# A change to a kernel

A Trainium2 kernel in Tile. Each change is traced through the code before it is run; then its result is given, and at the end why.

## The inputs

From the reference program:

~~~python
D_MODEL = 1024
BATCH = 1
SEQ = 1024
DEPTH = 1
D_MIX = D_MODEL
ATT_HEADS = 8
ATT_KV_HEADS = 2
ATT_HEAD_DIM = D_MIX // 16
ATT_WIDTH = ATT_HEADS * ATT_HEAD_DIM
ATT_KV_WIDTH = ATT_KV_HEADS * ATT_HEAD_DIM
WINDOW = 128
MLSTM_HEADS = 4
MLSTM_WIDTH = D_MIX - ATT_WIDTH
MLSTM_HEAD_DIM = MLSTM_WIDTH // MLSTM_HEADS
MLSTM_CHUNK = 64
QK_CONV_WIDTH = 4
IN_COLS = ATT_WIDTH + 2 * ATT_KV_WIDTH + 4 * MLSTM_WIDTH + 2 * MLSTM_HEADS
X_HEADS = 4
X_HEAD_DIM = D_MODEL // X_HEADS
MEM_LEN = 256
D_FF = 2816
FFN_CONV_WIDTH = 3
RMS_EPS = 1e-6
NEG_BIG = -1e30
kernel_name = 'hybrid_swa_mlstm_convffn_block'
_drawn_inputs = setup_inputs
def setup_inputs(seed: int = 0) -> dict:
    key = jax.random.key(seed)
    ks = jax.random.split(key, 22)
    f32 = jnp.float32
    def nrm(k, shape, scale):
        return jax.random.normal(k, shape, f32) * scale
    def gain(k, shape):
        return 1.0 + 0.02 * jax.random.normal(k, shape, f32)
    L = DEPTH
    f_bias = jnp.linspace(3.0, 6.0, MLSTM_HEADS, dtype=f32)
    return {
        'x': nrm(ks[0], (BATCH, SEQ, D_MODEL), 1.0),
        'mem': nrm(ks[1], (BATCH, MEM_LEN, D_MODEL), 1.0),
        'norm_mix_g': gain(ks[2], (L, D_MODEL)),
        'w_in': nrm(ks[3], (L, D_MODEL, IN_COLS), D_MODEL ** -0.5),
        'b_gate_if': jnp.concatenate(
            [nrm(ks[4], (L, MLSTM_HEADS), 0.1),
             f_bias[None] + nrm(ks[5], (L, MLSTM_HEADS), 0.1)], axis=-1),
        'conv_qk_w': nrm(ks[6], (L, QK_CONV_WIDTH, 2 * MLSTM_WIDTH), QK_CONV_WIDTH ** -0.5),
        'conv_qk_b': nrm(ks[7], (L, 2 * MLSTM_WIDTH), 0.02),
        'attn_sinks': nrm(ks[8], (L, ATT_HEADS), 0.5),
        'w_out': nrm(ks[9], (L, D_MIX, D_MODEL), D_MIX ** -0.5),
        'norm_xattn_g': gain(ks[10], (L, D_MODEL)),
        'norm_mem_g': gain(ks[11], (L, D_MODEL)),
        'wq_x': nrm(ks[12], (L, D_MODEL, X_HEADS * X_HEAD_DIM), D_MODEL ** -0.5),
        'wkv_x': nrm(ks[13], (L, D_MODEL, 2 * X_HEADS * X_HEAD_DIM), D_MODEL ** -0.5),
        'wo_x': nrm(ks[14], (L, X_HEADS * X_HEAD_DIM, D_MODEL), D_MODEL ** -0.5),
        'norm_ffn_g': gain(ks[15], (L, D_MODEL)),
        'w_up': nrm(ks[16], (L, D_MODEL, 2 * D_FF), D_MODEL ** -0.5),
        'conv_ffn_w': nrm(ks[17], (L, FFN_CONV_WIDTH, D_FF), FFN_CONV_WIDTH ** -0.5),
        'conv_ffn_b': nrm(ks[18], (L, D_FF), 0.02),
        'w_down': nrm(ks[19], (L, D_FF, D_MODEL), D_FF ** -0.5),
        'norm_final_g': gain(ks[20], (D_MODEL,)),
    }
def setup_inputs(seed=0):
    import zlib
    import numpy as np
    out = dict(_drawn_inputs(seed))
    spreads = {}
    factors = {'norm_mix_g': 7.131,
     'conv_qk_b': 42.356,
     'attn_sinks': 39.88,
     'norm_xattn_g': 8.0,
     'norm_mem_g': 8.0,
     'norm_ffn_g': 10.735,
     'conv_ffn_b': 30.078,
     'norm_final_g': 25.684}
    for name, (base, spread) in spreads.items():
        noise = np.random.default_rng([zlib.crc32(name.encode()), seed]).standard_normal(out[name].shape)
        drawn = base * np.exp(spread * noise) if base else spread * noise
        out[name] = jnp.asarray(drawn.astype(out[name].dtype))
    for name, factor in factors.items():
        out[name] = (out[name] * factor).astype(out[name].dtype)
    return out
~~~

## The kernel

This version passes the check below. Parts that the changes do not touch are left out, as marked.

~~~python
from contextlib import ExitStack
import concourse.bass as bass
import concourse.tile as tile
from concourse import mybir
from concourse.masks import make_identity
from concourse._compat import with_exitstack
F32 = mybir.dt.float32
F32R = mybir.dt.float32r
AF = mybir.ActivationFunctionType
ALU = mybir.AluOpType
AX = mybir.AxisListType
PSUM = bass.MemoryType.PSUM
DRAM = bass.MemoryType.DRAM
P = 128
S = 1024
D = 1024
KT = D // P
NB = S // P
HALF = 512
NM = 256
FF = 2816
NFF = FF // P
EPS = 1e-6
AH = 8
HD = 64
MH = 4
# ... lines 27 to 34 stand in the diff
    tc: tile.TileContext,
    x, mem, norm_mix_g, w_in, b_gate_if, conv_qk_w, conv_qk_b, attn_sinks,
    w_out, norm_xattn_g, norm_mem_g, wq_x, wkv_x, wo_x, norm_ffn_g, w_up,
# ... lines 38 to 44 stand in the diff
    scr = ctx.enter_context(tc.tile_pool(name="scr", bufs=1, space=DRAM))
    mm = ctx.enter_context(tc.tile_pool(name="mm", bufs=3, space=PSUM))
    sm = ctx.enter_context(tc.tile_pool(name="sm", bufs=5, space=PSUM))
    def slot(name, dt=F32, pool=None):
        return (pool or big).tile([P, SLOT], dt, tag="t", name=name)
    def full(name, dt=F32, pool=None):
        return slot(name, dt, pool)[:, :S]
    def ps_mm(name):
        return mm.tile([P, HALF], F32, tag="mm", name=name)
    def ps_sm(name):
        return sm.tile([P, HALF], F32, tag="sm", name=name)
    ident = const.tile([P, P], F32, name="ident")
    make_identity(nc, ident)
    ones = const.tile([P, P], F32, name="ones")
# ... lines 59 to 86 stand in the diff
        raw = wpool.tile([P, WSLOT], F32, tag="raw", name=f"raw{wi[0]}")
        hi = wpool.tile([P, WSLOT], F32R, tag="ws", name=f"whi{wi[0]}", bufs=6)
# ... lines 89 to 96 stand in the diff
        hi, lo = load_w([(lambda t: t.rearrange("p (k c) -> p k c", k=kn), src)], kn * n)
        return [t[:, :kn * n].rearrange("p (k c) -> p k c", k=kn) for t in (hi, lo)]
    def three(ps, whi, wlo, ahi, alo, first, last, wstat=True):
        if wstat:
            T.matmul(ps, lhsT=whi, rhs=ahi, start=first, stop=False)
            T.matmul(ps, lhsT=whi, rhs=alo, start=False, stop=False)
            T.matmul(ps, lhsT=wlo, rhs=ahi, start=False, stop=last)
        else:
# ... lines 105 to 111 stand in the diff
            nn = min(HALF, n - h0)
            ps = ps_mm(f"{name}_{h0}")
            ks = order or range(len(act))
            for k in ks:
# ... lines 116 to 121 stand in the diff
            A.copy(hi, ps)
            V.tensor_tensor(lo, ps, hi.bitcast(F32), op=ALU.subtract)
# ... lines 124 to 129 stand in the diff
        G.tensor_tensor(dst, dst, mhalf[:, 0:1].broadcast_to([P, n]) if n > NB else mhalf[:, :n], op=ALU.pow)
    x2d = x[0]
    xT_d = scr.tile([KT, P, S], F32, name="xT_d")
    x1_d = scr.tile([KT, P, S], F32, name="x1_d")
    gate_d = scr.tile([8, S], F32, name="gate_d")
    r1 = const.tile([P, NB], F32, name="r1")
    hT = [(full(f"hh{k}", F32R), full(f"hl{k}", F32R)) for k in range(KT)]
# ... lines 137 to 165 stand in the diff
            pr = ps_sm(f"p{name}{h0}")
            for i in range(4):
                dg = const.tile([P, P], F32, tag="dg", name=f"dg{name}{h0}_{i}", bufs=2)
                V.tensor_scalar(dg, ident, r[:, h0 * 4 + i:h0 * 4 + i + 1], None, op0=ALU.mult)
                T.matmul(pr[:, i * P:(i + 1) * P], lhsT=ones, rhs=dg, start=True, stop=True)
            V.tensor_copy(dst[:, h0 * HALF:(h0 + 1) * HALF], pr)
        return dst
    rbc = broadcast_r(r1, "rbc")
    win = w_in[0]
# ... lines 175 to 197 stand in the diff
        V.scalar_tensor_tensor(e, fg, -1.0, fg, op0=ALU.mult, op1=ALU.max)
        A.activation(e, e, AF.Exp, scale=-1.0)
        z = const.tile([P, NB, 4], F32, name="z")
        V.tensor_scalar(z, e, 2.0, None, op0=ALU.add)
        V.reciprocal(z, z)
        V.tensor_tensor(z, z, e, op=ALU.mult)
        z2 = const.tile([P, NB, 4], F32, name="z2")
        V.tensor_tensor(z2, z, z, op=ALU.mult)
# ... lines 206 to 209 left out
        V.scalar_tensor_tensor(pl, pl, 1.0, z, op0=ALU.add, op1=ALU.mult)
        V.tensor_scalar(fg, fg, 0.0, None, op0=ALU.min)
# ... lines 212 to 214 left out
        for dst, src in ((iT, lambda i: gat[:, i, 0:4]), (lfT, lambda i: fg[:, i, :])):
            for h0 in range(2):
                pg = ps_sm("pg")
# ... lines 218 to 221 left out
        V.tensor_tensor_scan(mrun, lfT, iT, 0.0, op0=ALU.add, op1=ALU.max)
# ... lines 223 to 226 left out
        V.tensor_tensor_scan(bcum, rst, lfT, 0.0, op0=ALU.mult, op1=ALU.add)
        gA = full("gA")[0:4, :]
        V.tensor_tensor(gA, bcum, mrun, op=ALU.subtract)
        G.dma_start(gate_d[0:4, :], gA)
        gB = full("gB")[0:4, :]
        V.tensor_tensor(gB, iT, bcum, op=ALU.subtract)
# ... lines 233 to 238 left out
        A.activation(gW, gW, AF.Exp)
        G.dma_start(gate_d[4:8, :], gW)
        A.activation(mrun, mrun, AF.Exp, scale=-1.0)
        tok = const.tile([P, 2, NB, 4], F32, name="tok")
        pg = ps_sm("pgt")
        for j, src in enumerate((gB, mrun)):
            for i in range(NB):
                o = j * 32 + i * 4
# ... lines 247 to 254 stand in the diff
                ci = s_ * 4 + h
                u = full(f"u{ci}")
                for ps, h0, nn in dense_T(w_cols(win, 768 + ci * P, P), hT, f"pmq{ci}"):
                    V.tensor_tensor(u[:, h0:h0 + nn], ps, rbc[:, h0:h0 + nn], op=ALU.mult)
                acc = full(f"acc{ci}")
                A.activation(acc, u, AF.Identity, scale=col(C_QK + 3 * 8 + ci), bias=col(B_QK + ci))
                for d in (1, 2, 3):
                    V.scalar_tensor_tensor(acc[:, d:], u[:, :S - d], col(C_QK + (3 - d) * 8 + ci), acc[:, d:],
                                           op0=ALU.mult, op1=ALU.add)
                A.activation(acc, acc, AF.Silu)
                qk.append(acc)
# ... lines 266 to 275 stand in the diff
                        sl = slice(i * P, (i + 1) * P)
                        for k in range(KT):
                            whi, wlo = parts[k // 4]
                            three(ps[:, 0:256], whi[:, k % 4, :], wlo[:, k % 4, :], hT[k][0][:, sl],
                                  hT[k][1][:, sl], k == 0, k == KT - 1, wstat=False)
                        for hh in (h, h + 1):
                            sp = ps[:, (hh - h) * P:(hh - h + 1) * P]
                            if which == 0:
# ... lines 284 to 290 left out
            W = abc.rearrange("p (c t) -> p c t", t=P)
# ... lines 292 to 299 left out
            for hf in range(2):
# ... lines 301 to 318 left out
                for ci in range(4):
                    c = hf * 4 + ci
                    sl = slice(c * P, (c + 1) * P)
                    cs = slice(ci * P, (ci + 1) * P)
# ... lines 323 to 335 left out
                        C = Cn
                    dn = ap.tile([P, 1], F32, tag="dn", name=f"dn{h}_{c}", bufs=4)
                    V.tensor_copy(dn, pn[:, 128:129])
                    V.scalar_tensor_tensor(dn, dn, -1.0, dn, op0=ALU.mult, op1=ALU.max)
                    V.tensor_tensor(dn, dn, tok[:, 1, c, h:h + 1], op=ALU.max)
                    V.reciprocal(dn, dn)
                    ho = ap.tile([P, P], F32, tag="ho", name=f"ho{h}_{c}", bufs=3)
# ... lines 343 to 351 stand in the diff
               allow_small_or_imprecise_dtypes=True)
        for h in range(AH):
            V.tensor_scalar(bias8[:, h, :], dist, -8.0 * 2.0 ** -(h + 1), None, op0=ALU.mult)
        G.affine_select(bias8, bias8, pattern=[[0, AH], [-1, 2 * P]], compare_op=ALU.is_ge,
                        fill=-8e30, base=P, channel_multiplier=1)
        G.affine_select(bias8, bias8, pattern=[[0, AH], [1, 2 * P]], compare_op=ALU.is_ge,
                        fill=-8e30, base=-1, channel_multiplier=-1)
        held, pos = None, [None]
        for j in range(4):
            srcq = [win[:, c:c + HD].rearrange("(k p) c -> p k c", p=P) for c in (HD * j, 256 + HD * j)]
# ... lines 362 to 371 stand in the diff
                lows = [0 if n else P for n in (n0, n0 + 1)]
                tag = f"{j}_{n0}"
                st = ap.tile([P, 24], F32, tag="st", name=f"st{tag}", bufs=4)
                mx, nm, sums, es, den, rd = [
                    st[:, 4 * q:4 * q + 4].rearrange("p (g b) -> p g b", g=2) for q in range(6)]
                sS = []
                for g in range(2):
                    gs = slice(g * HD, (g + 1) * HD)
                    pss = ps_sm(f"ps{tag}_{g}").rearrange("p (b c) -> p b c", b=2)
                    sg_ = ap.tile([P, HALF], F32, tag="w2", name=f"sS{tag}_{g}", bufs=8)
# ... lines 382 to 389 stand in the diff
                                               0.125, -1e30, ALU.add, ALU.max, mx[:, g, b_:b_ + 1])
                V.scalar_tensor_tensor(nm, mx, -1.0, nskj.unsqueeze(2).broadcast_to([P, 2, 2]),
                                       op0=ALU.mult, op1=ALU.min)
                V.tensor_tensor(es, nm, skj.unsqueeze(2).broadcast_to([P, 2, 2]), op=ALU.add)
                A.activation(es, es, AF.Exp)
                for g in range(2):
                    for b_ in range(2):
                        lo = lows[b_]
                        A.activation(sS[g][:, b_, lo:], sS[g][:, b_, lo:], AF.Exp, bias=nm[:, g, b_:b_ + 1],
                                     accum_out=sums[:, g, b_:b_ + 1])
# ... lines 400 to 402 left out
            def values(n0, got, j=j):
                lows, tag, rd, sS = got
                hf = n0 // 4
                if n0 % 4 == 0:
                    pos[0] = ps_sm(f"po{j}_{hf}")
                po = pos[0]
                for g in range(2):
                    gs = slice(g * HD, (g + 1) * HD)
                    pt = ps_sm(f"pt{tag}_{g}").rearrange("p (b k c) -> p b k c", b=2, k=2)
                    pT = ap.tile([P, HALF], F32, tag="w2", name=f"pT{tag}_{g}", bufs=8)
                    pT = pT.rearrange("p (b k c) -> p b k c", b=2, k=2)
                    for b_ in range(2):
                        lo = lows[b_]
# ... lines 416 to 419 left out
                    if lows[0]:
                        A.copy(pT[:, 0, 1, :], pt[:, 0, 1, :])
                        A.copy(pT[:, 1], pt[:, 1])
                    else:
                        A.copy(pT, pt)
                    for b_ in range(2):
                        n, k0 = n0 + b_, lows[b_] // P
                        for kc in range(k0, 2):
# ... lines 428 to 434 stand in the diff
                    held()
                held = lambda n0=n0, got=got, f=values: f(n0, got)
        held()
    ep = ctx.enter_context(tc.tile_pool(name="ep", bufs=6, reuse_waits="tile"))
    hm = [slot(f"hm{q}", F32R, ep)[:, :S].rearrange("p (k m) -> p k m", k=4) for q in range(4)]
    wkv = wkv_x[0]
    mn = []
    for i in range(2):
# ... lines 443 to 446 left out
        A.activation(sq, t, AF.Square, accum_out=rm)
        rstd_of(rm, rm)
        A.activation(t, t, AF.Copy, scale=rm)
        mn.append(t)
    for k in range(KT):
        pt = ps_sm(f"ptm{k}")
        for i in range(2):
# ... lines 454 to 464 stand in the diff
            sl = slice(h0, h0 + HALF)
            split_psum(src[:, sl], hi[:, sl], lo[:, sl], gain)
        return hi, lo
    def residual_in(dram, ct, name, pool=None):
        t = full(name, pool=pool)
        nc.sync.dma_start(t, dram[ct])
        return t
    def square_sum(acc, src, first):
        if first:
            A.activation(acc, src, AF.Square)
        else:
            t = full("sqt")
            w = src.shape[1]
            A.activation(t[:, :w], src, AF.Square)
            G.tensor_tensor(acc, acc, t[:, :w], op=ALU.add)
    def rstd_cols(acc, name):
        pr = ps_sm(f"pr_{name}")
        for i in range(NB):
            T.matmul(pr[:, i:i + 1], lhsT=acc[:, i * P:(i + 1) * P], rhs=ones[:, 0:1], start=True, stop=True)
        r = const.tile([P, NB], F32, name=f"r_{name}")
        V.tensor_copy(r, pr[:, 0:NB])
# ... lines 486 to 492 stand in the diff
    late = []
    for ct in range(KT):
        c0 = ct * P
        views = []
        for j in range(4):
            for s_, r0 in ((0, HD * j), (HD, 256 + HD * j)):
                views.append((lambda t, j=j, s_=s_: t[s_:s_ + HD, j * P:(j + 1) * P], wout[r0:r0 + HD, c0:c0 + P]))
# ... lines 500 to 503 left out
        x1 = residual_in(xT_d, ct, f"x1_{ct}")
        for ps, h0, nn in dense_T(w, cs_, f"py{ct}", order=order):
            sl = slice(h0, h0 + nn)
            V.tensor_tensor(x1[:, sl], ps, x1[:, sl], op=ALU.add)
            square_sum(sqx[:, sl], x1[:, sl], ct == 0)
        A.dma_start(x1_d[ct], x1)
        late.append((ct, x1))
# ... lines 511 to 521 stand in the diff
            split_psum(ps, kx[ct // 4][:, ct % 4, :], kx[2 + ct // 4][:, ct % 4, :])
    vx = [full(f"vx{q}", F32R) for q in range(4)]
    for hf in range(2):
        pss = [ps_mm(f"pvx{hf}_{m}") for m in range(2)]
        for kk in range(4):
            whi, wlo = w_cols(wkv, 1024 + hf * HALF, HALF, k0=2 * kk, kn=2)
            for m in range(2):
                for k in range(2):
                    kg = 2 * kk + k
                    three(pss[m], whi[:, k, :], wlo[:, k, :], hmk[kg][0][:, m * P:(m + 1) * P],
# ... lines 532 to 537 stand in the diff
        for h in range(XH):
            qx = []
            for s_ in range(2):
                ct = 2 * h + s_
                hi, lo = full(f"qxh{ct}", F32R), full(f"qxl{ct}", F32R)
# ... lines 543 to 549 stand in the diff
                st = xp.tile([P, 8], F32, tag="st", name=f"st{tag}", bufs=4)
                mx, nm, sums, rd = [st[:, 2 * q:2 * q + 2] for q in range(4)]
                sS = xp.tile([P, 2, NM], F32, tag="sS", name=f"sS{tag}", bufs=3)
                for ii in range(2):
                    sl = slice((i0 + ii) * P, (i0 + ii + 1) * P)
                    for s_ in range(2):
                        ct = 2 * h + s_
# ... lines 557 to 560 left out
                for ii in range(2):
                    A.activation(sS[:, ii, :], pss[:, ii, :], AF.Exp, bias=nm[:, ii:ii + 1],
                                 scale=rxs[:, i0 + ii:i0 + ii + 1], accum_out=sums[:, ii:ii + 1])
# ... lines 564 to 567 left out
            def values(i0, got, h=h, o2=o2):
                tag, sS = got
                hf = i0 // 4
# ... lines 571 to 573 left out
                pt = ps_sm(f"pt{tag}").rearrange("p (m i t) -> p m i t", m=2, i=2)
                for m in range(2):
                    for ii in range(2):
                        T.transpose(pt[:, m, ii, :], sS[:, ii, m * P:(m + 1) * P], ident)
                sl = slice((i0 % 4) * P, (i0 % 4 + 2) * P)
                split_psum(pt.rearrange("p m i t -> p m (i t)"), ath[:, :, sl], atl[:, :, sl])
                if i0 % 4 == 2:
                    for d in range(2):
                        po = ps_sm(f"pox{h}_{hf}_{d}")
# ... lines 583 to 589 stand in the diff
                    held()
# ... lines 591 to 597 stand in the diff
    for ct in range(KT):
        w = w_cols(wo_x[0], ct * P, P)
        xr = residual_in(x1_d, ct, f"x2_{ct}", ep if ct < 6 else None)
        for ps, h0, nn in dense_T(w, os_, f"pyx{ct}"):
            sl = slice(h0, h0 + nn)
            V.tensor_tensor(xr[:, sl], ps, xr[:, sl], op=ALU.add)
            square_sum(sqf[:, sl], xr[:, sl], ct == 0)
        x2.append(xr)
        late.append((ct, xr))
# ... lines 607 to 626 stand in the diff
            A.copy(hi[:, sl], acc[:, sl])
            V.tensor_tensor(lo[:, sl], acc[:, sl], hi[:, sl].bitcast(F32), op=ALU.subtract)
# ... lines 629 to 682 stand in the diff
        'norm_xattn_g', 'norm_mem_g', 'wq_x', 'wkv_x', 'wo_x', 'norm_ffn_g', 'w_up', 'conv_ffn_w',
        'conv_ffn_b', 'w_down', 'norm_final_g']
_OUTS = [((1, 1024, 1024), 'float32')]
def kernel(**inputs):
    import numpy as _np
    import concourse.bacc as _bacc
    import concourse.tile as _tile
# ... lines 690 to 693 left out
    for name in _INS:
        a = _np.ascontiguousarray(inputs[name])
        arrays[f"in_{name}_dram"] = a
        args.append(nc.dram_tensor(f"in_{name}_dram", a.shape, _mybir.dt.from_np(a.dtype), kind="ExternalInput").ap())
    for i, (shape, dtype) in enumerate(_OUTS):
        dt = _mybir.dt.from_np(_np.dtype(dtype))
        args.append(nc.dram_tensor(f"out_{i}_dram", shape, dt, kind="ExternalOutput").ap())
# ... lines 701 to 705 left out
~~~

## The check

Each version is built for the chip and then run in the instruction-level simulator with its race detector on. The run must end, and the outputs must be finite and agree with the reference within bounds. A version can fail by a data race, a semaphore race, a deadlock, NaN or inf, wrong values, a read of memory that it has not written, or a refusal by the build. The simulator fills memory that was never written with NaN and refuses most reads of bytes that still belong to an earlier tile. Tile gives a tile its slot at its first write; tiles of one tag take their slots in the order in which the code first writes them, while other ready work may be reordered; a deadlock over slots is found when the kernel is built.

## Change 1, to the kernel above

~~~diff
--- before.py
+++ after.py
@@ -27,8 +27,21 @@
 MD = 128
 XH = 4
 SLOT = 1032
-WSLOT = 1088
+WSLOT = 1024
 FGROUPS = [4, 4, 4, 4, 4, 2]
+class Pinned:
+    on = False
+    def __init__(self, tc, eng):
+        self.tc, self.eng, self.last = tc, eng, None
+    def __getattr__(self, name):
+        f = getattr(self.eng, name)
+        def call(*a, **k):
+            ins = f(*a, **k)
+            if Pinned.on:
+                self.tc.keep_in_program_order(ins)
+                self.last = ins.ins
+            return ins
+        return call
 @with_exitstack
 def kernel_body(
     ctx: ExitStack,
@@ -38,7 +51,7 @@
     conv_ffn_w, conv_ffn_b, w_down, norm_final_g, out,
 ):
     nc = tc.nc
-    V, A, G, T = nc.vector, nc.scalar, nc.gpsimd, nc.tensor
+    V, A, G, T = [Pinned(tc, e) for e in (nc.vector, nc.scalar, nc.gpsimd, nc.tensor)]
     const = ctx.enter_context(tc.tile_pool(name="const", bufs=1))
     wpool = ctx.enter_context(tc.tile_pool(name="wpool", bufs=3))
     big = ctx.enter_context(tc.tile_pool(name="big", bufs=33, reuse_waits="tile"))
@@ -59,28 +72,40 @@
     V.memset(ones, 1.0)
     mhalf = const.tile([P, NB], F32, name="mhalf")
     V.memset(mhalf, -0.5)
-    rowsA = const.tile([72, P], F32, name="rowsA")
-    rowsB = const.tile([88, P], F32, name="rowsB")
-    for r0, src in ((0, norm_mix_g), (8, norm_xattn_g), (16, norm_mem_g), (24, norm_ffn_g)):
-        A.dma_start(rowsA[r0:r0 + 8, :], src.rearrange("o (k p) -> (o k) p", p=P))
-    A.dma_start(rowsA[32:64, :], conv_qk_w.rearrange("o t (k p) -> (o t k) p", p=P))
-    A.dma_start(rowsA[64:72, :], conv_qk_b.rearrange("o (k p) -> (o k) p", p=P))
-    A.dma_start(rowsB[0:66, :], conv_ffn_w.rearrange("o t (k p) -> (o t k) p", p=P))
-    A.dma_start(rowsB[66:88, :], conv_ffn_b.rearrange("o (k p) -> (o k) p", p=P))
+    warm = const.tile([P, 1], F32, name="warm")
+    A.activation(warm, ones[:, 0:1], AF.Square)
+    gmix = const.tile([8, P], F32, name="gmix")
+    A.dma_start(gmix, norm_mix_g.rearrange("o (k p) -> (o k) p", p=P))
     vec = const.tile([P, 160], F32, name="vec")
-    pv = ps_sm("pvec")
-    T.transpose(pv[:, 0:72], rowsA, ident[0:72, 0:72])
-    T.transpose(pv[:, 72:160], rowsB, ident[0:88, 0:88])
-    V.tensor_copy(vec, pv[:, 0:160])
+    pv = ps_sm("pvec0")
+    T.transpose(pv[:, 0:8], gmix, ident[0:8, 0:8])
+    V.tensor_copy(vec[:, 0:8], pv[:, 0:8])
     def col(i):
         return vec[:, i:i + 1]
     G_MIX, G_X, G_MEM, G_FFN, C_QK, B_QK, C_FF, B_FF = 0, 8, 16, 24, 32, 64, 72, 138
+    def small_vectors():
+        rowsA = const.tile([64, P], F32, name="rowsA")
+        rowsB = const.tile([88, P], F32, name="rowsB")
+        for r0, src in ((0, norm_xattn_g), (8, norm_mem_g), (16, norm_ffn_g)):
+            G.dma_start(rowsA[r0:r0 + 8, :], src.rearrange("o (k p) -> (o k) p", p=P))
+        G.dma_start(rowsA[24:56, :], conv_qk_w.rearrange("o t (k p) -> (o t k) p", p=P))
+        G.dma_start(rowsA[56:64, :], conv_qk_b.rearrange("o (k p) -> (o k) p", p=P))
+        G.dma_start(rowsB[0:66, :], conv_ffn_w.rearrange("o t (k p) -> (o t k) p", p=P))
+        G.dma_start(rowsB[66:88, :], conv_ffn_b.rearrange("o (k p) -> (o k) p", p=P))
+        G.dma_start(bgate, b_gate_if.partition_broadcast(P).rearrange("q o n -> q (o n)"))
+        G.dma_start(sink, attn_sinks.partition_broadcast(P).rearrange("q o n -> q (o n)"))
+        vec_rows.extend([rowsA, rowsB])
+    vec_rows = []
+    def vector_columns():
+        rowsA, rowsB = vec_rows
+        pv = ps_sm("pvec")
+        T.transpose(pv[:, 0:64], rowsA, ident[0:64, 0:64])
+        T.transpose(pv[:, 64:152], rowsB, ident[0:88, 0:88])
+        V.tensor_copy(vec[:, 8:160], pv[:, 0:152])
+        V.tensor_scalar(nsink, sink, -1.0, None, op0=ALU.mult)
     bgate = const.tile([P, 8], F32, name="bgate")
-    A.dma_start(bgate, b_gate_if.partition_broadcast(P).rearrange("q o n -> q (o n)"))
     sink = const.tile([P, 8], F32, name="sink")
-    A.dma_start(sink, attn_sinks.partition_broadcast(P).rearrange("q o n -> q (o n)"))
     nsink = const.tile([P, 8], F32, name="nsink")
-    V.tensor_scalar(nsink, sink, -1.0, None, op0=ALU.mult)
     wi = [0]
     def load_w(views, width):
         wi[0] += 1
@@ -89,8 +114,12 @@
         lo = wpool.tile([P, WSLOT], F32R, tag="ws", name=f"wlo{wi[0]}", bufs=6)
         for fn, src in views:
             nc.sync.dma_start(fn(raw[:, :width]), src)
-        A.copy(hi[:, :width], raw[:, :width])
-        G.tensor_tensor(lo[:, :width], raw[:, :width], hi[:, :width].bitcast(F32), op=ALU.subtract)
+        with ExitStack() as after:
+            if wi[0] <= 3:
+                for eng in (A, G):
+                    after.enter_context(tc.issue_after(eng.last))
+            A.copy(hi[:, :width], raw[:, :width])
+            G.tensor_tensor(lo[:, :width], raw[:, :width], hi[:, :width].bitcast(F32), op=ALU.subtract)
         return hi, lo
     def w_cols(w, c0, n, k0=0, kn=KT):
         src = w[k0 * P:(k0 + kn) * P, c0:c0 + n].rearrange("(k p) c -> p k c", p=P)
@@ -105,7 +134,7 @@
             T.matmul(ps, lhsT=ahi, rhs=whi, start=first, stop=False)
             T.matmul(ps, lhsT=ahi, rhs=wlo, start=False, stop=False)
             T.matmul(ps, lhsT=alo, rhs=whi, start=False, stop=last)
-    def dense_T(w, act, name, n=S, order=None):
+    def dense_T(w, act, name, n=S, order=None, mid=None):
         whi, wlo = w
         res = []
         for h0 in range(0, n, HALF):
@@ -116,6 +145,8 @@
                 three(ps[:, :nn], whi[:, k, :], wlo[:, k, :],
                       act[k][0][:, h0:h0 + nn], act[k][1][:, h0:h0 + nn], k == ks[0], k == ks[-1])
             res.append((ps[:, :nn], h0, nn))
+            if mid is not None and h0 == 0:
+                mid()
         return res
     def split_psum(ps, hi, lo, scale=None):
         if scale is None:
@@ -124,6 +155,11 @@
         else:
             A.activation(hi, ps, AF.Copy, scale=scale)
             V.scalar_tensor_tensor(lo, ps, scale, hi.bitcast(F32), op0=ALU.mult, op1=ALU.subtract)
+    def split_full(src, name):
+        hi, lo = full(name + "h", F32R), full(name + "l", F32R)
+        A.copy(hi, src)
+        V.tensor_tensor(lo, src, hi.bitcast(F32), op=ALU.subtract)
+        return hi, lo
     def rstd_of(dst, src):
         G.tensor_scalar(dst, src, 1.0 / D, EPS, op0=ALU.mult, op1=ALU.add)
         n = dst.shape[1]
@@ -137,29 +173,89 @@
     ssq = const.tile([P, NB], F32, name="ssq")
     xn = []
     for i in range(NB):
-        t = full(f"xn{i}")
-        nc.sync.dma_start(t, x2d[i * P:(i + 1) * P, :])
-        xn.append(t)
-    for hf in range(2):
+        xn.append(full(f"xn{i}"))
+    vraw = [full(f"vraw{kk}")[:, :784].rearrange("p (k c) -> p k c", k=2) for kk in range(4)]
+    def load_x(hf):
+        for i in range(hf * 4, hf * 4 + 4):
+            nc.sync.dma_start(xn[i], x2d[i * P:(i + 1) * P, :])
+    Pinned.on = True
+    load_x(0)
+    for kk in range(4):
+        rows = w_in[0][2 * kk * P:2 * (kk + 1) * P, :].rearrange("(k p) c -> p k c", p=P)
+        nc.sync.dma_start(vraw[kk][:, :, 0:256], rows[:, :, 1792:2048])
+        nc.sync.dma_start(vraw[kk][:, :, 256:384], rows[:, :, 640:768])
+        nc.sync.dma_start(vraw[kk][:, :, 384:392], rows[:, :, 2816:2824])
+    load_x(1)
+    small_vectors()
+    junk = full("junk")
+    xs = {}
+    def squares(hf):
+        for i in range(hf * 4, hf * 4 + 4):
+            A.activation(junk, xn[i], AF.Square, accum_out=ssq[:, i:i + 1])
+        hs = slice(hf * 4, hf * 4 + 4)
+        rstd_of(r1[:, hs], ssq[:, hs])
+    def transposed(hf, k):
         sl = slice(hf * HALF, (hf + 1) * HALF)
+        pt = ps_sm(f"ptx{hf}_{k}")
+        for i in range(4):
+            T.transpose(pt[:, i * P:(i + 1) * P], xn[hf * 4 + i][:, k * P:(k + 1) * P], ident)
+        hi, lo = hT[k][0][:, sl], hT[k][1][:, sl]
+        if k % 2 == 0:
+            t = wpool.tile([P, WSLOT], F32, tag="ws", name=f"xs{hf}_{k}", bufs=6)
+            xs[hf] = t[:, :S].rearrange("p (k t) -> p k t", k=2)
+        if k % 4 == 1:
+            xg = full(f"xg{hf}_{k}")[:, :HALF]
+            A.activation(xg, pt, AF.Copy, scale=col(G_MIX + k))
+            A.copy(hi, xg)
+            G.tensor_tensor(lo, xg, hi.bitcast(F32), op=ALU.subtract)
+        else:
+            split_psum(pt, hi, lo, col(G_MIX + k))
+        if k % 4 == 2:
+            A.copy(xs[hf][:, k % 2, :], pt)
+        else:
+            V.tensor_copy(xs[hf][:, k % 2, :], pt)
+        if k % 2:
+            nc.sync.dma_start(xT_d[k - 1:k + 1].rearrange("k p t -> p k t")[:, :, sl], xs[hf])
+    squares(0)
+    vparts = []
+    for k in range(KT):
+        transposed(0, k)
+        if k % 2:
+            n, raw = k // 2, vraw[k // 2]
+            hi, lo = [full(f"v{q}{n}", F32R)[:, :784].rearrange("p (k c) -> p k c", k=2) for q in ("hi", "lo")]
+            A.copy(hi, raw)
+            (V if n == 3 else G).tensor_tensor(lo, raw, hi.bitcast(F32), op=ALU.subtract)
+            vparts.append((hi, lo))
+    vs = full("vs").rearrange("p (i c) -> p i c", c=P)
+    gat = const.tile([P, NB, 8], F32, name="gat")
+    va = [None] * MH
+    sg = [None] * MH
+    def value_tile(h):
+        va[h] = slot(f"va{h}")[:, :NB * 129].rearrange("p (c d) -> p c d", c=NB)
+        V.memset(va[h][:, :, 128:129], 1.0)
+    for h in (0, 1):
+        value_tile(h)
+    def first_values(i):
+        ps = ps_mm(f"pvg{i}")
+        sl = slice(i * P, (i + 1) * P)
         for k in range(KT):
-            pt = (ps_mm if k % 2 else ps_sm)(f"ptx{hf}_{k}")
-            for i in range(4):
-                T.transpose(pt[:, i * P:(i + 1) * P], xn[hf * 4 + i][:, k * P:(k + 1) * P], ident)
-            hi, lo = hT[k][0][:, sl], hT[k][1][:, sl]
-            xs = full(f"xs{hf}_{k}")[:, :HALF]
-            if k % 2:
-                xg = full(f"xg{hf}_{k}")[:, :HALF]
-                A.activation(xg, pt, AF.Copy, scale=col(G_MIX + k))
-                A.copy(hi, xg)
-                G.tensor_tensor(lo, xg, hi.bitcast(F32), op=ALU.subtract)
-            else:
-                split_psum(pt, hi, lo, col(G_MIX + k))
-            V.tensor_copy(xs, pt)
-            nc.sync.dma_start(xT_d[k][:, sl], xs)
-    for i in range(NB):
-        A.activation(xn[i], xn[i], AF.Square, accum_out=ssq[:, i:i + 1])
-    rstd_of(r1, ssq)
+            whi, wlo = vparts[k // 2]
+            three(ps[:, 0:392], whi[:, k % 2, :], wlo[:, k % 2, :], hT[k][0][:, sl], hT[k][1][:, sl],
+                  k == 0, k == KT - 1, wstat=False)
+        for h in (0, 1):
+            A.activation(va[h][:, i, 0:128], ps[:, h * P:(h + 1) * P], AF.Copy, scale=r1[:, i:i + 1])
+        V.tensor_scalar(vs[:, i, :], ps[:, 256:384], r1[:, i:i + 1], None, op0=ALU.mult)
+        V.scalar_tensor_tensor(gat[:, i, :], ps[:, 384:392], r1[:, i:i + 1], bgate,
+                               op0=ALU.mult, op1=ALU.add)
+    squares(1)
+    for i in range(4):
+        first_values(i)
+        transposed(1, 2 * i)
+        transposed(1, 2 * i + 1)
+    vector_columns()
+    Pinned.on = False
+    for i in range(4, NB):
+        first_values(i)
     def broadcast_r(r, name):
         dst = full(name)
         for h0 in range(2):
@@ -175,23 +271,6 @@
     cat = [None] * KT
     with ExitStack() as actx:
         ap = actx.enter_context(tc.tile_pool(name="ap", bufs=1, reuse_waits="tile"))
-        vs = full("vs").rearrange("p (i c) -> p i c", c=P)
-        gat = const.tile([P, NB, 8], F32, name="gat")
-        srcv = win[:, 640:768].rearrange("(k p) c -> p k c", p=P)
-        srcg = win[:, 2816:2824].rearrange("(k p) c -> p k c", p=P)
-        vhi, vlo = load_w([(lambda t: t.rearrange("p (k c) -> p k c", k=KT)[:, :, 0:128], srcv),
-                           (lambda t: t.rearrange("p (k c) -> p k c", k=KT)[:, :, 128:136], srcg)], 8 * 136)
-        vhi = vhi.rearrange("p (k c) -> p k c", k=KT)
-        vlo = vlo.rearrange("p (k c) -> p k c", k=KT)
-        for i in range(NB):
-            ps = ps_mm(f"pvg{i}")
-            sl = slice(i * P, (i + 1) * P)
-            for k in range(KT):
-                three(ps[:, 0:136], vhi[:, k, :], vlo[:, k, :], hT[k][0][:, sl], hT[k][1][:, sl],
-                      k == 0, k == KT - 1, wstat=False)
-            A.activation(vs[:, i, :], ps[:, 0:128], AF.Copy, scale=r1[:, i:i + 1])
-            V.scalar_tensor_tensor(gat[:, i, :], ps[:, 128:136], r1[:, i:i + 1], bgate,
-                                   op0=ALU.mult, op1=ALU.add)
         fg = const.tile([P, NB, 4], F32, name="fg")
         V.tensor_copy(fg, gat[:, :, 4:8])
         e = const.tile([P, NB, 4], F32, name="e")
@@ -247,8 +326,6 @@
                 T.transpose(pg[:, o:o + 4], src[:, i * P:(i + 1) * P], ident[0:4, 0:4])
         V.tensor_copy(tok.rearrange("p j c h -> p (j c h)"), pg[:, 0:64])
         inv = MD ** -0.5
-        va = [None] * MH
-        sg = [None] * MH
         for h in range(MH):
             qk = []
             for s_ in range(2):
@@ -266,10 +343,12 @@
             q, k_ = qk
             if h % 2 == 0:
                 for hh in (h, h + 1):
-                    va[hh] = slot(f"va{hh}")[:, :NB * 129].rearrange("p (c d) -> p c d", c=NB)
-                    V.memset(va[hh][:, :, 128:129], 1.0)
+                    if va[hh] is None:
+                        value_tile(hh)
                     sg[hh] = full(f"sg{hh}").rearrange("p (c d) -> p c d", c=NB)
                 for which, base in ((0, 1792), (1, 2304)):
+                    if h == 0 and which == 0:
+                        continue
                     parts = [w_cols(win, base + h * P, 2 * P, k0=kk, kn=4) for kk in (0, 4)]
                     for i in range(NB):
                         ps = ps_mm(f"pvo{h}_{which}_{i}")
@@ -343,9 +422,18 @@
                     V.scalar_tensor_tensor(ho, pn[:, 0:128], dn, sg[h][:, c, :], op0=ALU.mult, op1=ALU.mult)
                     T.transpose(pht[:, cs], ho, ident)
                 A.copy(cat[4 + h][:, hf * HALF:(hf + 1) * HALF], pht)
-        kT = full("kT")
+        kh = [full(f"kh{g}", F32R) for g in range(2)]
+        kl = [full(f"kl{g}", F32R) for g in range(2)]
         for ps, h0, nn in dense_T(w_cols(win, 512, P), hT, "pk"):
-            V.tensor_tensor(kT[:, h0:h0 + nn], ps, rbc[:, h0:h0 + nn], op=ALU.mult)
+            sl = slice(h0, h0 + nn)
+            t = full(f"k32_{h0}")[:, :nn]
+            V.tensor_tensor(t, ps, rbc[:, sl], op=ALU.mult)
+            for g in range(2):
+                gs, os = slice(g * HD, (g + 1) * HD), slice((1 - g) * HD, (2 - g) * HD)
+                A.copy(kh[g][gs, sl], t[gs])
+                A.copy(kh[g][os, sl], t[gs])
+                V.tensor_tensor(kl[g][gs, sl], t[gs], kh[g][gs, sl].bitcast(F32), op=ALU.subtract)
+                V.tensor_tensor(kl[g][os, sl], t[gs], kh[g][gs, sl].bitcast(F32), op=ALU.subtract)
         bias8 = ap.tile([P, AH, 2 * P], F32, name="bias8")
         dist = full("dist")[:, :2 * P]
         G.iota(dist, pattern=[[-1, 2 * P]], base=P, channel_multiplier=1,
@@ -362,10 +450,21 @@
             wq = load_w([(lambda t: t.rearrange("p (k c) -> p k c", k=KT)[:, :, 0:HD], srcq[0]),
                          (lambda t: t.rearrange("p (k c) -> p k c", k=KT)[:, :, HD:P], srcq[1])], S)
             wq = [t[:, :S].rearrange("p (k c) -> p k c", k=KT) for t in wq]
-            qT = full(f"qT{j}")
+            qT = [full(f"qT{j}_{g}", F32R) for g in range(2)]
             for ps, h0, nn in dense_T(wq, hT, f"pq{j}"):
-                V.tensor_tensor(qT[:, h0:h0 + nn], ps, rbc[:, h0:h0 + nn], op=ALU.mult)
-            cat[j] = full(f"cat{j}")
+                sl = slice(h0, h0 + nn)
+                t = full(f"q32_{j}_{h0}")[:, :nn]
+                V.tensor_tensor(t, ps, rbc[:, sl], op=ALU.mult)
+                for g in range(2):
+                    gs, os = slice(g * HD, (g + 1) * HD), slice((1 - g) * HD, (2 - g) * HD)
+                    A.copy(qT[g][gs, sl], t[gs])
+                    V.tensor_tensor(qT[g][os, sl], t[gs], qT[g][gs, sl].bitcast(F32), op=ALU.subtract)
+            if j < 3:
+                cat[j] = full(f"cat{j}")
+            else:
+                for c in (4, 5, 6, 7, 0, 1):
+                    cat[c] = split_full(cat[c], f"c{c}")
+                cat[j] = full("c3h", F32R), full("c3l", F32R)
             skj = sink.rearrange("p (g j) -> p j g", g=2)[:, j, :]
             nskj = nsink.rearrange("p (g j) -> p j g", g=2)[:, j, :]
             def scores(n0, j=j, qT=qT, skj=skj, nskj=nskj):
@@ -382,8 +481,9 @@
                     sS.append(sg_.rearrange("p (b c) -> p b c", b=2))
                     for b_ in range(2):
                         n, lo = n0 + b_, lows[b_]
-                        T.matmul(pss[:, b_, lo:], lhsT=qT[gs, n * P:(n + 1) * P],
-                                 rhs=kT[gs, (n - 1) * P + lo:(n + 1) * P], start=True, stop=True)
+                        for kk in (kh, kl):
+                            T.matmul(pss[:, b_, lo:], lhsT=qT[g][:, n * P:(n + 1) * P],
+                                     rhs=kk[g][:, (n - 1) * P + lo:(n + 1) * P], start=kk is kh, stop=kk is kl)
                     for b_ in range(2):
                         lo = lows[b_]
                         V.tensor_tensor_reduce(sS[g][:, b_, lo:], pss[:, b_, lo:], bias8[:, j + 4 * g, lo:],
@@ -428,7 +528,13 @@
                             T.matmul(po[gs, (n % 4) * P:(n % 4 + 1) * P], lhsT=vs[:, n - 1 + kc, gs],
                                      rhs=pT[:, b_, kc, :], start=kc == k0, stop=kc == 1)
                 if n0 % 4 == 2:
-                    V.tensor_copy(cat[j][:, hf * HALF:(hf + 1) * HALF], po)
+                    sl = slice(hf * HALF, (hf + 1) * HALF)
+                    if j < 3:
+                        V.tensor_copy(cat[j][:, sl], po)
+                        if hf and j == 2:
+                            cat[j] = split_full(cat[j], f"c{j}")
+                    else:
+                        split_psum(po, cat[j][0][:, sl], cat[j][1][:, sl])
             for n0 in range(0, NB, 2):
                 got = scores(n0)
                 if held is not None:
@@ -454,11 +560,6 @@
             T.transpose(pt[:, i * P:(i + 1) * P], mn[i][:, k * P:(k + 1) * P], ident)
         split_psum(pt[:, 0:NM], hm[k // 4][:, k % 4, :], hm[2 + k // 4][:, k % 4, :], col(G_MEM + k))
     hmk = [(hm[k // 4][:, k % 4, :], hm[2 + k // 4][:, k % 4, :]) for k in range(KT)]
-    def split_full(src, name):
-        hi, lo = full(name + "h", F32R), full(name + "l", F32R)
-        A.copy(hi, src)
-        G.tensor_tensor(lo, src, hi.bitcast(F32), op=ALU.subtract)
-        return hi, lo
     def split_gain(src, name, gain):
         hi, lo = full(name + "h", F32R), full(name + "l", F32R)
         for h0 in range(0, S, HALF):
@@ -486,7 +587,7 @@
         rstd_of(r, r)
         return r
     order = (4, 5, 6, 7, 0, 1, 2, 3)
-    cs_ = {k: split_full(cat[k], f"c{k}") for k in order}
+    cs_ = {k: cat[k] if isinstance(cat[k], tuple) else split_full(cat[k], f"c{k}") for k in order}
     wout = w_out[0]
     sqx = full("sqx")
     hx = []
@@ -511,11 +612,6 @@
         if ct < 5 or ct == KT - 1:
             hx += [split_gain(t, f"hx{c}", col(G_X + c)) for c, t in late]
             late = []
-    rx = rstd_cols(sqx, "x")
-    rxs = const.tile([P, NB], F32, name="rxs")
-    V.tensor_scalar(rxs, rx, 1.0 / 16.0, None, op0=ALU.mult)
-    nrxs = const.tile([P, NB], F32, name="nrxs")
-    V.tensor_scalar(nrxs, rx, -1.0 / 16.0, None, op0=ALU.mult)
     kx = [full(f"kx{q}", F32R).rearrange("p (t m) -> p t m", t=4) for q in range(4)]
     for ct in range(KT):
         for ps, _, nn in dense_T(w_cols(wkv, ct * P, P), hmk, f"pkx{ct}", n=NM):
@@ -532,6 +628,11 @@
                           hmk[kg][1][:, m * P:(m + 1) * P], kg == 0, kg == KT - 1, wstat=False)
         for m in range(2):
             split_psum(pss[m], vx[m][:, hf * HALF:(hf + 1) * HALF], vx[2 + m][:, hf * HALF:(hf + 1) * HALF])
+    rx = rstd_cols(sqx, "x")
+    rxs = const.tile([P, NB], F32, name="rxs")
+    V.tensor_scalar(rxs, rx, 1.0 / 16.0, None, op0=ALU.mult)
+    nrxs = const.tile([P, NB], F32, name="nrxs")
+    V.tensor_scalar(nrxs, rx, -1.0 / 16.0, None, op0=ALU.mult)
     oT = []
     held, at = None, [None]
     with tc.tile_pool(name="xp", bufs=3, reuse_waits="tile") as xp:
@@ -543,7 +644,12 @@
                 for ps, h0, nn in dense_T(w_cols(wq_x[0], ct * P, P), hx, f"pqx{ct}"):
                     split_psum(ps, hi[:, h0:h0 + nn], lo[:, h0:h0 + nn])
                 qx.append((hi, lo))
-            o2 = [full(f"ox{h}_{d}", pool=ep if h < 3 else None) for d in range(2)]
+            if h < XH - 1:
+                o2 = [full(f"ox{h}_{d}", pool=ep) for d in range(2)]
+            else:
+                for c in range(4):
+                    oT[c] = split_full(oT[c], f"o{c}")
+                o2 = [(full(f"o{2 * h + d}h", F32R), full(f"o{2 * h + d}l", F32R)) for d in range(2)]
             def scores(i0, h=h, qx=qx):
                 tag = f"x{h}_{i0}"
                 pss = ps_sm(f"ps{tag}").rearrange("p (i m) -> p i m", i=2)
@@ -583,7 +689,14 @@
                         ds_ = slice((2 * h + d) * P, (2 * h + d + 1) * P)
                         for m in range(2):
                             three(po, vx[m][:, ds_], vx[2 + m][:, ds_], ath[:, m, :], atl[:, m, :], m == 0, m == 1)
-                        A.copy(o2[d][:, hf * HALF:(hf + 1) * HALF], po)
+                        sl = slice(hf * HALF, (hf + 1) * HALF)
+                        if h < XH - 1:
+                            A.copy(o2[d][:, sl], po)
+                        else:
+                            split_psum(po, o2[d][0][:, sl], o2[d][1][:, sl])
+                    if hf and h == XH - 2:
+                        for d in range(2):
+                            oT[2 * h + d] = split_full(oT[2 * h + d], f"o{2 * h + d}")
             for i0 in range(0, NB, 2):
                 got = scores(i0)
                 if held is not None:
@@ -591,7 +704,7 @@
                 held = lambda i0=i0, got=got, f=values: f(i0, got)
             oT += o2
         held()
-    os_ = [split_full(oT[k], f"o{k}") for k in range(KT)]
+    os_ = oT
     sqf = full("sqf")
     hf_ = []
     x2 = []
@@ -607,20 +720,36 @@
         if ct < 5 or ct == KT - 1:
             hf_ += [split_gain(t, f"hf{c}", col(G_FFN + c)) for c, t in late]
             late = []
-    rfb = broadcast_r(rstd_cols(sqf, "f"), "rfb")
+    rfb = []
+    def ffn_norm():
+        rfb.append(broadcast_r(rstd_cols(sqf, "f"), "rfb"))
+    def natural_residual():
+        res = []
+        for i in range(NB):
+            t = full(f"x2n{i}")
+            for c4 in range(2):
+                pt = ps_sm(f"ptn{i}_{c4}")
+                for c in range(4):
+                    T.transpose(pt[:, c * P:(c + 1) * P], x2[c4 * 4 + c][:, i * P:(i + 1) * P], ident)
+                A.copy(t[:, c4 * HALF:(c4 + 1) * HALF], pt)
+            res.append(t)
+        return res
     wup, wdn = w_up[0], w_down[0]
+    fp = ctx.enter_context(tc.tile_pool(name="fp", bufs=2, reuse_waits="tile"))
+    firsts = [sum(FGROUPS[:g]) for g in range(len(FGROUPS))]
     def hidden(f):
-        u = full(f"fu{f}")
-        for ps, h0, nn in dense_T(w_cols(wup, f * P, P), hf_, f"pg{f}"):
-            V.tensor_tensor(u[:, h0:h0 + nn], ps, rfb[:, h0:h0 + nn], op=ALU.mult)
-        acc = full(f"fa{f}")
+        u = full(f"fu{f}", pool=ep)
+        for ps, h0, nn in dense_T(w_cols(wup, f * P, P), hf_, f"pg{f}", mid=None if f else ffn_norm):
+            V.tensor_tensor(u[:, h0:h0 + nn], ps, rfb[0][:, h0:h0 + nn], op=ALU.mult)
+        acc = full(f"fa{f}", pool=ep)
         A.activation(acc, u, AF.Identity, scale=col(C_FF + 2 * NFF + f), bias=col(B_FF + f))
         for d in (1, 2):
             V.scalar_tensor_tensor(acc[:, d:], u[:, :S - d], col(C_FF + (2 - d) * NFF + f), acc[:, d:],
                                    op0=ALU.mult, op1=ALU.add)
         A.activation(acc, acc, AF.Silu)
-        G.tensor_tensor(acc, acc, rfb, op=ALU.mult)
-        hi, lo = full(f"fh{f}", F32R), full(f"fl{f}", F32R)
+        G.tensor_tensor(acc, acc, rfb[0], op=ALU.mult)
+        pool = fp if f in firsts else big
+        hi, lo = full(f"fh{f}", F32R, pool), full(f"fl{f}", F32R, pool)
         for ps, h0, nn in dense_T(w_cols(wup, FF + f * P, P), hf_, f"pu{f}"):
             sl = slice(h0, h0 + nn)
             V.tensor_tensor(acc[:, sl], ps, acc[:, sl], op=ALU.mult)
@@ -629,54 +758,43 @@
         return hi, lo
     f0 = 0
     pend = []
+    xr_ = None
     for gi, gn in enumerate(FGROUPS):
         while len(pend) < gn:
             pend.append(hidden(f0 + len(pend)))
+            if xr_ is None:
+                xr_ = natural_residual()
         cur = pend
         last = gi == len(FGROUPS) - 1
-        nxt = []
+        nxt = [] if last else [hidden(f0 + gn)]
+        def down_weights(h):
+            return [w_cols(wdn, h * HALF, HALF, k0=f0 + k, kn=2) for k in range(0, gn, 2)]
+        def down(i, h, ws):
+            ps = ps_mm(f"pd{gi}_{i}_{h}")
+            sl, cs = slice(i * P, (i + 1) * P), slice(h * HALF, (h + 1) * HALF)
+            for k in range(gn):
+                whi, wlo = ws[k // 2]
+                three(ps, whi[:, k % 2, :], wlo[:, k % 2, :], cur[k][0][:, sl], cur[k][1][:, sl],
+                      k == 0, k == gn - 1, wstat=False)
+            V.tensor_tensor(xr_[i][:, cs], ps, xr_[i][:, cs], op=ALU.add)
         if not last:
-            nxt.append(hidden(f0 + gn))
-        per = 8 // gn
-        if not last:
-            for cg in range(0, KT, per):
-                w = w_cols(wdn, cg * P, per * P, k0=f0, kn=gn)
-                for cc in range(per):
-                    ct = cg + cc
-                    for ps, h0, nn in dense_T([t[:, :, cc * P:(cc + 1) * P] for t in w], cur, f"pd{gi}_{ct}"):
-                        V.tensor_tensor(x2[ct][:, h0:h0 + nn], ps, x2[ct][:, h0:h0 + nn], op=ALU.add)
+            for h in range(2):
+                ws = down_weights(h)
+                for i in range(NB):
+                    down(i, h, ws)
         else:
             gfb = full("gfb")
             nc.sync.dma_start(gfb, norm_final_g.partition_broadcast(P))
-            sq3 = full("sq3")
-            ws = [w_cols(wdn, cg * P, per * P, k0=f0, kn=gn) for cg in range(0, KT, per)]
-            for hf in range(2):
-                sl = slice(hf * HALF, (hf + 1) * HALF)
-                for ct in range(KT):
-                    w = [t[:, :, (ct % per) * P:(ct % per + 1) * P] for t in ws[ct // per]]
-                    ps = ps_mm(f"pdl{hf}_{ct}")
-                    for k in range(gn):
-                        three(ps, w[0][:, k, :], w[1][:, k, :], cur[k][0][:, sl], cur[k][1][:, sl],
-                              k == 0, k == gn - 1)
-                    V.tensor_tensor(x2[ct][:, sl], ps, x2[ct][:, sl], op=ALU.add)
-                    square_sum(sq3[:, sl], x2[ct][:, sl], ct == 0)
-                pr = ps_sm(f"pr3_{hf}")
-                for i in range(4):
-                    t0 = hf * HALF + i * P
-                    T.matmul(pr[:, i:i + 1], lhsT=sq3[:, t0:t0 + P], rhs=ones[:, 0:1], start=True, stop=True)
-                r3 = const.tile([P, 4], F32, name=f"r3_{hf}")
-                V.tensor_copy(r3, pr[:, 0:4])
+            ws = [down_weights(h) for h in range(2)]
+            for i in range(NB):
+                for h in range(2):
+                    down(i, h, ws[h])
+                ot = full(f"ot{i}")
+                r3 = const.tile([P, 1], F32, name=f"r3_{i}", tag="r3", bufs=3)
+                A.activation(ot, xr_[i], AF.Square, accum_out=r3)
                 rstd_of(r3, r3)
-                for i in range(4):
-                    t0 = hf * HALF + i * P
-                    ot = full(f"ot{hf}_{i}")
-                    for c4 in range(2):
-                        pt = ps_sm(f"pto{hf}_{i}_{c4}")
-                        for c in range(4):
-                            T.transpose(pt[:, c * P:(c + 1) * P], x2[c4 * 4 + c][:, t0:t0 + P], ident)
-                        cs = slice(c4 * HALF, (c4 + 1) * HALF)
-                        V.scalar_tensor_tensor(ot[:, cs], pt, r3[:, i:i + 1], gfb[:, cs], op0=ALU.mult, op1=ALU.mult)
-                    nc.sync.dma_start(out[0][t0:t0 + P, :], ot)
+                V.scalar_tensor_tensor(ot, xr_[i], r3, gfb, op0=ALU.mult, op1=ALU.mult)
+                nc.sync.dma_start(out[0][i * P:(i + 1) * P, :], ot)
         f0 += gn
         pend = nxt
 _INS = ['x', 'mem', 'norm_mix_g', 'w_in', 'b_gate_if', 'conv_qk_w', 'conv_qk_b', 'attn_sinks', 'w_out',
~~~

### Trace

1. The hunks in order.
 - `WSLOT` goes from 1088 to 1024; a `Pinned` wrapper goes over the four engines.
 - Small vectors are split into `gmix` (early) and `small_vectors`/`vector_columns` (later); `load_w` gains `issue_after` for its first three calls; `dense_T` gains `mid`; `split_full` moves up and subtracts on V.
 - The prologue is rewritten: `xn`, `vraw`, `junk`, `xs` (tag "ws"), `vhi/vlo`, early `va` and `gat`, `first_values`.
 - Attention: keys and queries become F32R pairs `kh/kl/qT`; `cat` is split early.
 - Cross-attention: `rx` is later; `oT` is split early.
 - FFN: `ffn_norm` as `mid`, `natural_residual`, a pool `fp` of 2, `u/acc` in `ep`, down projection in token layout.

2. Weight slots. Widths are KT·128, 4·256 and 2·512, all 1024; the 8·136 = 1088 load is removed. `FGROUPS` entries are even, so `range(0, gn, 2)` with `kn=2` covers every row. The shrink holds.

3. Vector columns. rowsA now holds xattn 0:8, mem 8:16, ffn 16:24, conv 24:56, bias 56:64; `vec[:, 8:160]` takes `pv[:, 0:152]`, so xattn is at 8, conv at 32, bias at 64, and rowsB at 72. These match `G_X … B_FF` (72+66 = 138). `col(G_MIX+k)` reads only `vec[:, 0:8]`, written from `gmix` beforehand. `bgate` and `sink` are loaded in `small_vectors()`, before `first_values` and `vector_columns`. Nothing is read unwritten.

4. Does the pinned prologue run out of the 33 slots of `big`? xn 8, vraw 4, junk 1 make 13. Each k adds 2 for hT; each odd k adds a v pair and frees one vraw. After k=6: 8+1+1+14+6 = 30. At hh7/hl7: 32. Transposes at k=7 are the last readers of xn0–3, so four come free before v3: 28+2 = 30, then 29 after vraw3. va0 and va1 give 31, and junk ends in `squares(1)`. vs brings 31 and xg1_1 32. Every wait is for an earlier instruction, so in-order engines do not block one another.

5. `xs` takes 8 tiles of tag "ws" against 6 slots; each is released by its store to `xT_d`, with no later consumer. View `[P,2,512]` matches `xT_d[k-1:k+1]` rearranged. `issue_after(eng.last)` needs a non-None `last`: the first `load_w` follows the pinned section, where A and G both issued work. It closes.

6. `first_values`: columns 0:256 are w_in 1792:2048 (heads 0, 1), 256:384 are 640:768, 384:392 the gates; 392 fp32 fit one bank. The skipped pass is `h == 0 and which == 0` only, and heads 2, 3 get `value_tile`. `r1[:, i]` for i<4 comes from `squares(0)`, for the rest from `squares(1)`. Values agree.

7. Keys and queries. `qT[g]` holds q-hi in rows gs and q-lo in rows os; `kh[g]` holds k-hi in both halves, `kl[g]` k-lo in both. Two K=128 matmuls give (qhi+qlo)·(khi+klo). For n=0, lo=128 gives keys 0:128. Groups in one bank: b_=0 finishes both matmuls before b_=1 starts, so the clearing of bits that the Trainium skill's PSUM page describes drops no open sum. Copies from t[gs] to rows os shift 64 partitions at starts 0 and 64; both V inputs start in one quadrant, so the hang condition on the Trainium skill's VectorE page is not met.

8. Splitting order. At j=3, cats 4–7, 0 and 1 are complete: `values(6)` of j=1 ran inside j=2. cat[2] is split within its own last `values`, inside j=3's loop, with `j` bound by default. For h=3, `oT[0..3]` are complete likewise, and oT[4], oT[5] are split in h=2's `values(6)`, after `oT += o2`. Slots at j=3: hT 16, rbc, vs, cat 4–7, keys 4, cats 0–2 make 29; plus qT 2 and two q32 reach 33, exactly the pool. The split of cats comes after hT's last matmuls, which free 16.

9. h=3 in cross-attention: hx 16, kx 4, vx 4, qx 4 = 28, before the eight split tiles. hx's last readers are those qx matmuls, so 16 return first. The tiles of lines 571–573 are left out; a couple fit.

10. FFN: could `u` for f=0 deadlock? `ep` has 6 slots, held by x2[0..5], whose last readers are in `natural_residual`, later in the code. Its transposes use sm banks, its copies go to `big`. `fu0` and `fa0` use ep; `fh0/fl0` use fp, so the only earlier first write in `big` is `rfb` (with its inputs ready). The mm banks of pg0 may stay held, but the transposes need none. Ready work may be reordered, so transposes run, x2 is released, and u gets its slot.

11. `fp` has two slots, both holding fh0/fl0, while `hidden(4)` precedes the down projection of group 0. Does that close a cycle? pu4's banks are released by `V.tensor_tensor(acc, ps, acc)`, which needs only acc in ep. Only `A.copy(hi…)` waits, and the subtract after it. The down matmuls need mm banks, loaded weights and group 0's tiles, none depending on fh4. They finish, free fh0/fl0, and the copy proceeds. `big`: hf 16, rfb 1, x2n 8, f1–f3 6 = 31. No cycle.

12. `mid` runs after the first half's matmuls, and `rfb[0]` is read only after `dense_T` returns. The down result is [tokens, 512], added into the transposed x2; per-token `r3` and `gfb` are right for that layout, and `ot` is overwritten after `r3` is taken.

13. SBUF in bytes at `fp`: big 33·4128 = 136224; wpool 9·4096 = 36864; ep 24768; fp 8256; total 206112. Against about 212,800 that leaves about 6,700 for const. Printed const tiles: ident and ones 1024, gmix/rowsA/rowsB 1536, vec 640, dg 1024, gat and tok 512, fg/e/z/z2 512, and about fifteen of 32 bytes (480): 5728. Some 1,000 bytes remain for tiles on left-out lines (`pl`, 128 if const). It fits on the printed lines, narrowly.

14. Forecast: a pass. The riskiest new access is the first write of `fu0` into `ep` ahead of the reads that free it, closed by `xr_ = natural_residual()` needing only sm banks and `big` slots. The residual doubts are the scheduler's reordering there and the narrow space of step 13.

Verdict before the run: it passes the check (chance of passing: 77 in 100).

### Result

The version passed the check.

## Why change 1 passed

A near version deadlocked:

~~~text
DeadlockException: Deadlock detected!
Tile fl3_7296 (needed by I-7355, InstTensorTensor from kernel.py::39) is waiting for a slot of tag 't' of pool 'big' (bufs=33); all of that tag's slots are held by fa3_7289, fh0_6804, fh1_7037, fh2_7166, fh3_7295, fl0_6805, fl1_7038, fl2_7167, hf0h_6187, hf0l_6188, hf1h_6259, hf1l_6260, hf2h_6331, hf2l_6332, hf3h_6403, hf3l_6404, hf4h_6475, hf4l_6476, hf5h_6679, hf5l_6680, hf6h_6685, hf6l_6686, hf7h_6691, hf7l_6692, rfb_6742, x2n0_6868, x2n1_6881, x2n2_6894, x2n3_6907, x2n4_6920, x2n5_6933, x2n6_6946, x2n7_6959.
[cut]
~~~

From that version to this one:

~~~diff
--- before.py
+++ after.py
@@ -28,5 +28,5 @@
 XH = 4
 SLOT = 1032
-WSLOT = 1088
+WSLOT = 1024
 FGROUPS = [4, 4, 4, 4, 4, 2]
 class Pinned:
@@ -736,9 +736,11 @@
         return res
     wup, wdn = w_up[0], w_down[0]
+    fp = ctx.enter_context(tc.tile_pool(name="fp", bufs=2, reuse_waits="tile"))
+    firsts = [sum(FGROUPS[:g]) for g in range(len(FGROUPS))]
     def hidden(f):
-        u = full(f"fu{f}")
+        u = full(f"fu{f}", pool=ep)
         for ps, h0, nn in dense_T(w_cols(wup, f * P, P), hf_, f"pg{f}", mid=None if f else ffn_norm):
             V.tensor_tensor(u[:, h0:h0 + nn], ps, rfb[0][:, h0:h0 + nn], op=ALU.mult)
-        acc = full(f"fa{f}")
+        acc = full(f"fa{f}", pool=ep)
         A.activation(acc, u, AF.Identity, scale=col(C_FF + 2 * NFF + f), bias=col(B_FF + f))
         for d in (1, 2):
@@ -747,5 +749,6 @@
         A.activation(acc, acc, AF.Silu)
         G.tensor_tensor(acc, acc, rfb[0], op=ALU.mult)
-        hi, lo = full(f"fh{f}", F32R), full(f"fl{f}", F32R)
+        pool = fp if f in firsts else big
+        hi, lo = full(f"fh{f}", F32R, pool), full(f"fl{f}", F32R, pool)
         for ps, h0, nn in dense_T(w_cols(wup, FF + f * P, P), hf_, f"pu{f}"):
             sl = slice(h0, h0 + nn)
~~~

The deciding place is the feed-forward stage, where the near version runs out of slots in `big`. The 33 holders in its message are 16 `hf` tiles, `rfb`, eight `x2n`, `fh0` to `fh3`, `fl0` to `fl2`, and `fa3`: 16+1+8+4+3+1 = 33. `fl3` would be the 34th. Its first write is the subtract that also reads `fa3`, so `fa3` cannot go first. The other holders are still needed by later work: by the down projection of group 0, or by later groups. The rule comes from the message: every slot of the tag is held.

This version moves `u` and `acc` with `pool=ep`, and sends `fh0`/`fl0` to a new pool with `pool = fp if f in firsts else big`. In `big` the same moment then holds 16+1+8 and `fh1` to `fl3`, 6 tiles: 31 of 33. Keeping `fh0` out of `big` likely matters a second way: `x2n` can take its slots without queueing behind `fh0`, which waits for a `fa0` slot in `ep`.

`fp` costs 2·4128 = 8256 bytes. `WSLOT = 1024` gives back 9·256 = 2304. On the printed tiles, with fourteen 32-byte slots in `const`, 1088 would exceed about 212,800 by about 1,300 (not run).

On a chip. No chip run of this version is shown, and a pass in the simulator leaves that open.

The trace in hindsight. Step 11 decided it, with its recounted 31 of 33 in `big` and the argument that `fh4` waits only for the down matmuls of group 0. Step 10 closes the other cycle, since `fu0` needs an `ep` slot that the residual transposes free. The pass settles for the build that the reordering step 10 relies on happened, and that the narrow sum of step 13 (about 1,000 bytes left on the printed tiles, recounted with fourteen 32-byte slots where the step says about fifteen) fitted. Step 13 rested on left-out const tiles, step 9 on left-out lines for its "couple" of tiles, and steps 10 and 11 on the scheduler taking other ready work.

To carry over. When tiles move between pools to free slots, count the live tiles of each tag at the peak, including the tile that the waiting instruction itself still reads, and check that the tiles which free the new pool do not queue behind those waiting for it.
